# A change to a kernel

A Trainium2 kernel in Tile. Each change is traced through the code before it is run; then its result is given, and at the end why.

## The inputs

From the reference program:

~~~python
D_MODEL = 1024
BATCH = 1
SEQ = 1024
DEPTH = 2
N_MIXERS = 2
RMS_EPS = 1e-6
LN_EPS = 1e-5
GMLP_EXPAND = 2
GMLP_WIDTH = GMLP_EXPAND * D_MODEL
GMLP_CHUNK = 128
GMLP_GROUPS = 8
GMLP_GROUP_WIDTH = GMLP_WIDTH // GMLP_GROUPS
HEAD_DIM = 64
HEADS_PER_GROUP = D_MODEL // HEAD_DIM
DILATED_GROUPS = ((128, 1), (512, 4), (2048, 16))
N_DIL_GROUPS = len(DILATED_GROUPS)
ATTN_WIDTH = HEADS_PER_GROUP * HEAD_DIM
ATTN_BLOCK = 128
ROPE_THETA = 10000.0
N_A_LAYERS = (DEPTH + 1) // 2
N_B_LAYERS = DEPTH // 2
kernel_name = "hybrid_gmlp_dilated_attn_trunk"
_drawn_inputs = setup_inputs
def setup_inputs(seed: int = 0) -> dict:
    key = jax.random.key(seed)
    ks = jax.random.split(key, 12)
    D = D_MODEL
    x = jax.random.normal(ks[0], (BATCH, SEQ, D), jnp.float32)
    norm_pre = 1.0 + 0.05 * jax.random.normal(ks[1], (DEPTH, D), jnp.float32)
    norm_post = 1.0 + 0.05 * jax.random.normal(ks[2], (DEPTH, D), jnp.float32)
    a_w_in = jax.random.normal(ks[3], (N_A_LAYERS, D, 3 * GMLP_WIDTH), jnp.float32) * D ** -0.5
    a_ln_g = 1.0 + 0.05 * jax.random.normal(ks[4], (N_A_LAYERS, GMLP_WIDTH), jnp.float32)
    a_ln_b = 0.02 * jax.random.normal(ks[5], (N_A_LAYERS, GMLP_WIDTH), jnp.float32)
    a_w_s = jax.random.normal(ks[6], (N_A_LAYERS, GMLP_GROUPS, GMLP_CHUNK, GMLP_CHUNK), jnp.float32) * GMLP_CHUNK ** -0.5
    a_b_s = 1.0 + 0.1 * jax.random.normal(ks[7], (N_A_LAYERS, GMLP_GROUPS, GMLP_CHUNK), jnp.float32)
    a_w_out = jax.random.normal(ks[8], (N_A_LAYERS, GMLP_WIDTH, D), jnp.float32) * GMLP_WIDTH ** -0.5
    b_w_in = jax.random.normal(ks[9], (N_B_LAYERS, D, N_DIL_GROUPS * 3 * ATTN_WIDTH + ATTN_WIDTH), jnp.float32) * D ** -0.5
    b_w_out = jax.random.normal(ks[10], (N_B_LAYERS, ATTN_WIDTH, D), jnp.float32) * ATTN_WIDTH ** -0.5
    return {"x": x, "norm_pre": norm_pre, "norm_post": norm_post,
            "a_w_in": a_w_in, "a_ln_g": a_ln_g, "a_ln_b": a_ln_b, "a_w_s": a_w_s,
            "a_b_s": a_b_s, "a_w_out": a_w_out, "b_w_in": b_w_in, "b_w_out": b_w_out}
def setup_inputs(seed=0):
    import zlib
    import numpy as np
    out = dict(_drawn_inputs(seed))
    spreads = {}
    factors = {'a_ln_b': 5.168}
    for name, (base, spread) in spreads.items():
        noise = np.random.default_rng([zlib.crc32(name.encode()), seed]).standard_normal(out[name].shape)
        drawn = base * np.exp(spread * noise) if base else spread * noise
        out[name] = __import__('jax').numpy.asarray(drawn.astype(out[name].dtype))
    for name, factor in factors.items():
        out[name] = (out[name] * factor).astype(out[name].dtype)
    return out
~~~

## The kernel

This version passes the check below.

~~~python
from collections import deque
from contextlib import ExitStack
import concourse.bass as bass
import concourse.tile as tile
from concourse import mybir
from concourse._compat import with_exitstack
from concourse.masks import make_identity
F32 = mybir.dt.float32
F32R = mybir.dt.float32r
AF = mybir.ActivationFunctionType
ALU = mybir.AluOpType
P = 128
T = 1024
D = 1024
NT = T // P
NK = D // P
GW = 2048
NG = 8
HD = 64
DILS = (1, 4, 8)
RATE = 0.55
WAIT = 8
RMS_EPS = 1e-6
LN_EPS = 1e-5
@with_exitstack
def trunk_kernel(
    ctx: ExitStack,
    tc: tile.TileContext,
    x: bass.AP,
    gpre: bass.AP,
    gpost: bass.AP,
    wv: bass.AP,
    wuz: bass.AP,
    lng: bass.AP,
    lnb: bass.AP,
    wst: bass.AP,
    bsp: bass.AP,
    woa: bass.AP,
    wb: bass.AP,
    wob: bass.AP,
    cosd: bass.AP,
    sind: bass.AP,
    maskd: bass.AP,
    mask2d: bass.AP,
    out: bass.AP,
):
    nc = tc.nc
    const = ctx.enter_context(tc.tile_pool(name="const", bufs=1))
    hpool = ctx.enter_context(tc.tile_pool(name="hpool", bufs=1))
    wp = ctx.enter_context(tc.tile_pool(name="wp", bufs=1))
    dram = ctx.enter_context(tc.tile_pool(name="dram", bufs=1, space=bass.MemoryType.DRAM))
    ps = ctx.enter_context(tc.tile_pool(name="ps", bufs=1, space=bass.MemoryType.PSUM))
    ident = const.tile([P, P], F32, name="ident")
    make_identity(nc, ident)
    nhalf = const.tile([P, 8], F32, name="nhalf")
    nc.vector.memset(nhalf, -0.5)
    x1d = dram.tile([T, D], F32, name="x1d")
    vd = [dram.tile([T, 256], F32, name=f"vd{g}") for g in range(NG)]
    yad = [dram.tile([P, T], F32, name=f"yad{c}") for c in range(16)]
    ybd = [dram.tile([P, T], F32, name=f"ybd{c}") for c in range(6)]
    od = [[dram.tile([3, T, 132], F32, name=f"od{q}_{pr}") for pr in range(2)] for q in range(4)]
    PSB = {"mm": 4, "s": 2, "t": 2}
    def psum(tag, shape, name):
        return ps.tile(shape, F32, tag=tag, bufs=PSB[tag], name=name)
    def mm3(pso, l_hi, l_lo, r_hi, r_lo, start, stop):
        nc.tensor.matmul(out=pso, lhsT=l_hi, rhs=r_hi, start=start, stop=False)
        nc.tensor.matmul(out=pso, lhsT=l_hi, rhs=r_lo, start=False, stop=False)
        nc.tensor.matmul(out=pso, lhsT=l_lo, rhs=r_hi, start=False, stop=stop)
    def add(out, a, b, eng=None):
        (eng or nc.vector).tensor_tensor(out=out, in0=a, in1=b, op=ALU.add)
    def sub(out, a, b, eng=None):
        (eng or nc.vector).tensor_tensor(out=out, in0=a, in1=b, op=ALU.subtract)
    def mul(out, a, b, eng=None):
        (eng or nc.vector).tensor_tensor(out=out, in0=a, in1=b, op=ALU.mult)
    def split(hi, lo, src):
        nc.scalar.copy(out=hi, in_=src)
        sub(lo, src, hi.bitcast(F32))
    def rstd_of(pool, sq, name):
        ms = pool.tile([P, 1], F32, tag="ms", name=f"ms_{name}", bufs=4)
        add(ms, sq[:, 0:1], sq[:, 1:2])
        nc.vector.tensor_scalar(out=ms, in0=ms, scalar1=1.0 / D, scalar2=RMS_EPS, op0=ALU.mult, op1=ALU.add)
        r = pool.tile([P, 1], F32, tag="rstd", name=f"rstd_{name}", bufs=4)
        nc.gpsimd.tensor_tensor(out=r, in0=ms, in1=nhalf[:, 0:1], op=ALU.pow)
        return r
    def squares(pool, sq, dh, src, name):
        junk = pool.tile([P, 512], F32, tag="junk", bufs=1, name=f"jk_{name}_{dh}")
        nc.scalar.activation(out=junk, in_=src, func=AF.Square, accum_out=sq[:, dh:dh + 1])
    def new_ops(name):
        his, los = {}, {}
        for i in range(1, 8):
            his[i] = hpool.tile([P, 4, 512], F32R, tag=f"ohi{i}", name=f"{name}_hi{i}")
            los[i] = hpool.tile([P, 4, 512], F32R, tag=f"olo{i}", name=f"{name}_lo{i}")
        return his, los
    flip = [0]
    def put_op(ops, i, a, t, name):
        flip[0] ^= 1
        pt = psum("s" if flip[0] else "t", [P, 4, P], f"pt_{name}_{i}")
        for j in range(4):
            nc.tensor.transpose(out=pt[:, j, :], in_=a[:, j * P:(j + 1) * P], identity=ident)
        split(ops[0][i][:, :, t * P:(t + 1) * P], ops[1][i][:, :, t * P:(t + 1) * P], pt)
    def put_top(ops, h0, t, name):
        put_op(ops, 1, h0[:, 0:512], t, name)
        put_op(ops, 2, h0[:, 512:1024], t, name)
    def put_rest(pool, ops, h0, h1, t, name):
        s = pool.tile([P, 4, 512], F32, tag="sums", bufs=1, name=f"sums_{name}")
        add(s[:, 0], h1[:, 0:512], h1[:, 512:1024])
        sub(s[:, 1], s[:, 0], h0[:, 0:512], nc.gpsimd)
        sub(s[:, 2], h0[:, 0:512], h1[:, 0:512], nc.gpsimd)
        sub(s[:, 3], h0[:, 512:1024], s[:, 1], nc.gpsimd)
        for i, a in ((4, h1[:, 512:1024]), (5, s[:, 0]), (6, s[:, 1]), (7, s[:, 2]), (3, s[:, 3])):
            put_op(ops, i, a, t, name)
    def norm_rows(pool, h, xt, gb, name):
        sq = pool.tile([P, 2], F32, tag="sqn", name=f"sqn_{name}", bufs=4)
        for dh in range(2):
            squares(pool, sq, dh, xt[:, dh * 512:dh * 512 + 512], name)
        r = rstd_of(pool, sq, name)
        nc.vector.scalar_tensor_tensor(out=h, in0=xt, scalar=r, in1=gb, op0=ALU.mult, op1=ALU.mult)
    def wtile(pool, tag, shape, dt, name):
        return pool.tile(shape, dt, tag=tag, bufs=WBUF[id(pool)][tag], name=name)
    WBUF = {id(wp): {"wraw": 5, "wt": 3, "whi": 4, "wlo": 4}}
    NORMAL = (1, 6, 2, 7, 5, 4, 3)
    EARLY = (1, 2, 4, 5, 6, 7, 3)
    def wprep(pool, src, shape, order, name):
        b = []
        for j in range(4):
            w = wtile(pool, "wraw", shape, F32, f"wb{j}_{name}")
            nc.sync.dma_start(out=w, in_=src(j))
            b.append(w)
        b11, b12, b21, b22 = b
        t1, t2, t4 = (wtile(pool, "wt", shape, F32, f"wt{j}_{name}") for j in (1, 2, 4))
        sub(t1, b12, b11, nc.gpsimd)
        sub(t2, b22, t1, nc.gpsimd)
        sub(b12, b22, b12, nc.gpsimd)
        sub(t4, b21, t2, nc.gpsimd)
        raws = {1: b11, 6: t2, 2: b21, 7: b12, 5: t1, 4: t4, 3: b22}
        def get(i):
            hi = wtile(pool, "whi", shape, F32R, f"whi{i}_{name}")
            lo = wtile(pool, "wlo", shape, F32R, f"wlo{i}_{name}")
            split(hi, lo, raws[i])
            return hi, lo
        return {i: get(i) for i in order}
    def seven(product, order, tags, NH, new, out, name, consume):
        J = range(NH)
        n = 0
        ms = {}
        def news(nm):
            return [new(f"{nm}_{j}_{name}") for j in J]
        for i in order:
            p = [psum(tags[n % 4], [P, 512], f"p{i}{j}_{name}") for j in J]
            n += 1
            yield from product(i, p)
            early = order is EARLY
            if i == 1:
                m1 = news("m1")
                for j in J:
                    nc.scalar.copy(out=m1[j], in_=p[j])
            elif i == 2:
                c = out(0, 0) or (news("c11") if early else m1)
                for j in J:
                    add(c[j], p[j], m1[j])
                consume(0, 0, c)
            elif i == 6:
                u2 = m1 if early else news("u2")
                for j in J:
                    add(u2[j], p[j], m1[j])
                if early:
                    u4 = news("u4")
                    for j in J:
                        add(u4[j], u2[j], m5[j], nc.gpsimd)
            elif i == 7:
                u3 = u2 if early else news("u3")
                for j in J:
                    add(u3[j], p[j], u2[j])
                if early:
                    for j in J:
                        add(m5[j], u3[j], m5[j], nc.gpsimd)
                        add(m4[j], u3[j], m4[j], nc.gpsimd)
                    consume(1, 1, m5)
                    consume(1, 0, m4)
            elif i == 5:
                m5 = out(1, 1) or news("m5")
                for j in J:
                    nc.scalar.copy(out=m5[j], in_=p[j])
                if not early:
                    u4 = u2
                    for j in J:
                        add(u4[j], u2[j], m5[j], nc.gpsimd)
                        add(m5[j], u3[j], m5[j], nc.gpsimd)
                    consume(1, 1, m5)
            elif i == 4:
                if early:
                    m4 = out(1, 0) or news("m4")
                    for j in J:
                        nc.scalar.copy(out=m4[j], in_=p[j])
                else:
                    c = out(1, 0) or u3
                    for j in J:
                        add(c[j], p[j], u3[j])
                    consume(1, 0, c)
            else:
                c = out(0, 1) or u4
                for j in J:
                    add(c[j], p[j], u4[j])
                consume(0, 1, c)
    def proj_t(src, ops, new, name, consume, out=lambda th, ct: None, order=NORMAL):
        w = wprep(wp, lambda j: src[:, j], [P, 4, P], order, name)
        def product(i, pp):
            whi, wlo = w[i]
            for k in range(4):
                mm3(pp[0], whi[:, k, :], wlo[:, k, :], ops[0][i][:, k, :], ops[1][i][:, k, :], k == 0, k == 3)
                yield
        def outs(th, ct):
            o = out(th, ct)
            return None if o is None else [o]
        yield from seven(product, order, ("mm",) * 4, 1, new, outs, name, lambda th, ct, a: consume(th, ct, a[0]))
    def run(gen):
        for _ in gen:
            pass
    actx = ExitStack()
    stp = actx.enter_context(tc.tile_pool(name="stp", bufs=1, reuse_waits="tile"))
    stats = stp.tile([P, NT, NG, 6], F32, name="stats")
    mv = stp.tile([P, NT, 2], F32, name="mv")
    lrs = stp.tile([P, NT], F32, name="lrs")
    lms = stp.tile([P, NT], F32, name="lms")
    WK = 6
    aops = new_ops("a")
    with ExitStack() as vctx:
        vp = vctx.enter_context(tc.tile_pool(name="vp", bufs=1, reuse_waits="tile"))
        WBUF[id(vp)] = {"wraw": 4, "wt": 3, "whi": 2, "wlo": 2}
        sp = vctx.enter_context(tc.tile_pool(name="sp", bufs=1, reuse_waits="tile"))
        g0b = sp.tile([P, D], F32, name="g0b")
        hh = {}
        for t in (0, 1, 2, 3, 4, 5, 6, 7):
            xt = sp.tile([P, D], F32, tag="wk", bufs=WK, name=f"x_{t}")
            nc.sync.dma_start(out=xt, in_=x[t * P:(t + 1) * P, :])
            if t == 0:
                nc.sync.dma_start(out=g0b, in_=gpre[0].partition_broadcast(P))
            norm_rows(sp, xt, xt, g0b, f"a{t}")
            hh[t] = xt
            if t < 4:
                put_top(aops, hh[t], t, f"a{t}")
            else:
                put_rest(sp, aops, hh[t - 4], hh[t], t - 4, f"a{t - 4}")
        for cv in range(4):
            order = EARLY if cv == 0 else NORMAL
            wk = [wprep(pool, lambda j, kh=kh: wv[cv, kh, :, j], [P, 2, 256], order, f"v{cv}{kh}") for kh, pool in enumerate((wp, vp))]
            def product(i, pp):
                for j in range(2):
                    for jj in range(2):
                        ts = slice((2 * j + jj) * P, (2 * j + jj + 1) * P)
                        for k in range(4):
                            whi, wlo = wk[k // 2][i]
                            mm3(pp[j][:, jj * 256:jj * 256 + 256], aops[0][i][:, k, ts], aops[1][i][:, k, ts], whi[:, k % 2, :], wlo[:, k % 2, :], k == 0, k == 3)
                        yield
            def newv(n):
                return vp.tile([P, 512], F32, tag="vu", bufs=8, name=f"v_{n}")
            def consume(th, nh, aps):
                g = 2 * cv + nh
                for j in range(2):
                    o = aps[j]
                    nc.scalar.activation(out=o, in_=o, func=AF.Gelu)
                    for jj in range(2):
                        t = 4 * th + 2 * j + jj
                        nc.vector.bn_stats(out=stats[:, t, g, :], in_=o[:, jj * 256:jj * 256 + 256])
                    r0 = (4 * th + 2 * j) * P
                    nc.sync.dma_start(out=vd[g][r0:r0 + 2 * P, :].rearrange("(b p) c -> p b c", p=P), in_=o.rearrange("p (b c) -> p b c", c=256))
            run(seven(product, order, ("mm", "mm", "s", "t"), 2, newv, lambda th, nh: None, f"v{cv}", consume))
    for t in range(NT):
        nc.vector.bn_aggr(out=mv[:, t, :], in_=stats[:, t, :, :])
    nc.vector.tensor_scalar(out=lms, in0=mv[:, :, 1], scalar1=LN_EPS, scalar2=None, op0=ALU.add)
    nc.gpsimd.tensor_tensor(out=lrs, in0=lms, in1=nhalf, op=ALU.pow)
    yp = actx.enter_context(tc.tile_pool(name="yp", bufs=1, reuse_waits="tile"))
    with ExitStack() as uctx:
        ap = uctx.enter_context(tc.tile_pool(name="ap", bufs=1, reuse_waits="tile"))
        for g in range(NG):
            def newa(n):
                return ap.tile([P, 512], F32, tag="u", bufs=13, name=f"a_{n}")
            v = ap.tile([P, NT, 256], F32, tag="v", bufs=2, name=f"v{g}")
            nc.sync.dma_start(out=v, in_=vd[g].rearrange("(b p) c -> p b c", p=P))
            lgb = ap.tile([P, 256], F32, tag="lgb", bufs=2, name=f"lgb{g}")
            lbb = ap.tile([P, 256], F32, tag="lbb", bufs=2, name=f"lbb{g}")
            nc.sync.dma_start(out=lgb, in_=lng[g].partition_broadcast(P))
            nc.sync.dma_start(out=lbb, in_=lnb[g].partition_broadcast(P))
            ws = ap.tile([P, P], F32, tag="ws", bufs=2, name=f"ws{g}")
            nc.sync.dma_start(out=ws, in_=wst[g])
            nc.gpsimd.affine_select(out=ws, in_=ws, pattern=[[1, P]], compare_op=ALU.is_ge, fill=0.0, base=0, channel_multiplier=-1)
            bb = ap.tile([P, P], F32, tag="bb", bufs=2, name=f"bb{g}")
            nc.sync.dma_start(out=bb, in_=bsp[g].partition_broadcast(P))
            us = {}
            def u_out(th, ct, o):
                nc.scalar.activation(out=o, in_=o, func=AF.Gelu)
                us[th, ct] = o
            run(proj_t(wuz[2 * g], aops, newa, f"u{g}", u_out))
            for t in range(NT):
                nc.vector.tensor_scalar(out=v[:, t, :], in0=v[:, t, :], scalar1=mv[:, t, 0:1], scalar2=lrs[:, t:t + 1], op0=ALU.subtract, op1=ALU.mult)
            mul(v, v, lgb.unsqueeze(1).broadcast_to([P, NT, 256]))
            add(v, v, lbb.unsqueeze(1).broadcast_to([P, NT, 256]))
            def z_out(th, ct, sz):
                nc.scalar.activation(out=sz, in_=sz, func=AF.Silu)
                psv = psum("s", [P, 4, P], f"psv_{g}_{ct}_{th}")
                for j in range(4):
                    nc.tensor.matmul(out=psv[:, j, :], lhsT=v[:, 4 * th + j, ct * P:ct * P + P], rhs=ws, start=True, stop=True)
                sv = newa(f"sv_{g}_{ct}_{th}")
                add(sv.rearrange("p (n t) -> p n t", t=P), psv, bb.unsqueeze(1).broadcast_to([P, 4, P]))
                mul(sz, sz, us[th, ct], nc.gpsimd)
                mul(sv, sv, sz)
                nc.sync.dma_start(out=yad[2 * g + ct][:, th * 512:th * 512 + 512], in_=sv)
            run(proj_t(wuz[2 * g + 1], aops, newa, f"z{g}", z_out))
    WK = 9
    bops = new_ops("b")
    with ExitStack() as octx:
        op = octx.enter_context(tc.tile_pool(name="op", bufs=1, reuse_waits="tile"))
        gpb = op.tile([P, D], F32, name="gpb")
        nc.sync.dma_start(out=gpb, in_=gpost[0].partition_broadcast(P))
        g1b = op.tile([P, D], F32, name="g1b")
        nc.sync.dma_start(out=g1b, in_=gpre[1].partition_broadcast(P))
        yts, sq2, hs = {}, {}, {}
        def wout_unit(tiles, dh):
            nm = f"{dh}_{tiles[0]}_{len(tiles)}"
            ds_ = slice(dh * 512, dh * 512 + 512)
            nt = len(tiles) // 2
            po = {}
            for t in tiles:
                po[t] = psum("mm", [P, 512], f"po_{dh}_{t}")
                if t not in yts:
                    yts[t] = op.tile([P, D], F32, tag="wk", bufs=WK, name=f"yt_{t}")
                    sq2[t] = op.tile([P, 2], F32, tag="sq2", bufs=8, name=f"sq2_{t}")
            for c in range(16):
                wr = wtile(wp, "wraw", [P, 512], F32, f"wr_{nm}_{c}")
                nc.sync.dma_start(out=wr, in_=woa[c, dh])
                oh = wtile(wp, "whi", [P, 512], F32R, f"oh_{nm}_{c}")
                ol = wtile(wp, "wlo", [P, 512], F32R, f"ol_{nm}_{c}")
                split(oh, ol, wr)
                yr = yp.tile([P, 2, nt, P], F32, tag="yr", bufs=4, name=f"yr_{nm}_{c}")
                t0 = tiles[0] * P
                nc.sync.dma_start(out=yr.rearrange("p h n t -> p h (n t)"), in_=yad[c].rearrange("p (h t) -> p h t", h=2)[:, :, t0:t0 + nt * P])
                yh = yp.tile([P, 2 * nt, P], F32R, tag="yh", bufs=3, name=f"yh_{nm}_{c}")
                yl = yp.tile([P, 2 * nt, P], F32R, tag="yl", bufs=3, name=f"yl_{nm}_{c}")
                split(yh, yl, yr.rearrange("p h n t -> p (h n) t"))
                for n, t in enumerate(tiles):
                    mm3(po[t], yh[:, n, :], yl[:, n, :], oh, ol, c == 0, c == 15)
            for t in tiles:
                nc.vector.tensor_copy(out=yts[t][:, ds_], in_=po[t])
                squares(op, sq2[t], dh, po[t], f"o{t}")
        def post(t):
            r = rstd_of(op, sq2[t], f"pa_{t}")
            xt = op.tile([P, D], F32, tag="wk", bufs=WK, name=f"xr_{t}")
            nc.sync.dma_start(out=xt, in_=x[t * P:(t + 1) * P, :])
            nc.vector.scalar_tensor_tensor(out=yts[t], in0=yts[t], scalar=r, in1=gpb, op0=ALU.mult, op1=ALU.mult)
            add(xt, xt, yts[t])
            nc.sync.dma_start(out=x1d[t * P:(t + 1) * P, :], in_=xt)
            norm_rows(op, yts[t], xt, g1b, f"b{t}")
            hs[t] = yts[t]
            if t < 4:
                put_top(bops, hs[t], t, f"b{t}")
            else:
                put_rest(op, bops, hs[t - 4], hs[t], t - 4, f"b{t - 4}")
        wout_unit((0, 1, 4, 5), 0)
        wout_unit((0, 1, 4, 5), 1)
        for t in (0, 4, 1, 5):
            post(t)
        wout_unit((2, 3, 6, 7), 0)
        wout_unit((2, 6), 1)
        post(2)
        post(6)
        wout_unit((3, 7), 1)
        post(3)
        post(7)
    actx.close()
    bctx = ExitStack()
    bp = bctx.enter_context(tc.tile_pool(name="bp", bufs=1, reuse_waits="tile"))
    def toks(a, g, b0, nb):
        if g == 0:
            return a[:, b0 * P:(b0 + nb) * P]
        if g == 1:
            n = b0 % 2
            return a.rearrange("p (l r) -> p r l", r=4)[:, b0 // 2, n * P:(n + nb) * P]
        return a.rearrange("p (l r) -> p r l", r=8)[:, b0, :]
    cos_t = bp.tile([P, T], F32, name="cos_t")
    sin_t = bp.tile([P, T], F32, name="sin_t")
    mask = bp.tile([P, 256], F32, name="mask")
    mask2 = bp.tile([P, P], F32, name="mask2")
    nc.sync.dma_start(out=cos_t, in_=cosd)
    nc.sync.dma_start(out=sin_t, in_=sind)
    nc.sync.dma_start(out=mask, in_=maskd)
    nc.sync.dma_start(out=mask2, in_=mask2d)
    def newb(n):
        return bp.tile([P, 512], F32, tag="u", bufs=10, name=f"b_{n}")
    def qk_tile(n):
        return bp.tile([P, T], F32, tag="qk", bufs=5, name=n)
    VS, QK, SZ = {}, {}, {}
    YL = {}
    def v_chunk(q, g, order=NORMAL):
        vts = [qk_tile(f"vt_{q}_{g}_{pr}") for pr in range(2)]
        yield from proj_t(wb[q * 10 + g * 3], bops, newb, f"bv{q}{g}", lambda th, ct, o: None,
                          lambda th, ct: vts[ct][:, th * 512:th * 512 + 512], order)
        for pr in range(2):
            V = bp.tile([P, 8, 2, 65], F32, tag="V", bufs=3, name=f"V_{q}_{g}_{pr}")
            nc.gpsimd.memset(V[:, :, :, 64:65], 1.0)
            for b4 in range(2):
                pt = psum("t", [P, 4, P], f"pvt_{q}_{g}_{pr}_{b4}")
                for j in range(4):
                    nc.tensor.transpose(out=pt[:, j, :], in_=toks(vts[pr], g, 4 * b4 + j, 1), identity=ident)
                nc.scalar.copy(out=V[:, 4 * b4:4 * b4 + 4, :, 0:64], in_=pt.rearrange("p j (h d) -> p j h d", d=64))
                yield
            VS[q, g, pr] = V
    def qk_chunk(q, g, pr):
        nm = f"{q}_{g}_{pr}"
        Qt = qk_tile(f"Q_{nm}")
        Kt = qk_tile(f"K_{nm}")
        got = {}
        def qk_out(th, xy, a):
            ts = slice(th * 512, th * 512 + 512)
            c = newb(f"c{xy}{th}_{nm}")
            mul(c, a, cos_t[:, ts])
            mul(a, a, sin_t[:, ts])
            got[th, xy] = (c, a)
            if (th, 1 - xy) not in got:
                return
            xc, xs = got[th, 0]
            yc, ys = got[th, 1]
            sub(xc, xc, ys)
            add(yc, yc, xs)
            for i, (dst, o) in enumerate(((Qt, 0), (Qt, 64), (Kt, 0), (Kt, 64))):
                nc.sync.dma_start(out=dst[o:o + 32, ts], in_=xc[32 * i:32 * i + 32, :])
                nc.sync.dma_start(out=dst[o + 32:o + 64, ts], in_=yc[32 * i:32 * i + 32, :])
        yield from proj_t(wb[q * 10 + g * 3 + 1 + pr], bops, newb, f"bqk{nm}", qk_out)
        QK[q, g, pr] = (Qt, Kt)
    def z_chunk(q):
        def z_out(th, ct, o):
            nc.scalar.activation(out=o, in_=o, func=AF.Silu)
            SZ[q, th, ct] = o
        yield from proj_t(wb[q * 10 + 9], bops, newb, f"bz{q}", z_out)
    def attention(q, g, pr):
        nm = f"{q}_{g}_{pr}"
        V = VS[q, g, pr]
        Qt, Kt = QK[q, g, pr]
        its = [(b4, b2, hh) for b4 in range(2) for b2 in range(2) for hh in range(2)]
        Ot, S, PTs = {}, {}, {}
        def prev_of(b):
            return (g == 0 and b > 0) or (g == 1 and b % 2 == 1)
        def scores(it):
            b4, b2, hh = it
            nn = f"{nm}_{b4}_{b2}_{hh}"
            hs_ = slice(64 * hh, 64 * hh + 64)
            if b4 not in Ot:
                Ot[b4] = bp.tile([P, 4, 2, 66], F32, tag="O", bufs=2, name=f"O_{nm}_{b4}")
            O = Ot[b4]
            pss = psum("s", [P, 2, 256], f"s_{nn}")
            St = bp.tile([P, 2, 256], F32, tag="St", bufs=2, name=f"St_{nn}")
            S[it] = St
            for j in range(2):
                bl = 2 * b2 + j
                b = 4 * b4 + bl
                prev = prev_of(b)
                o0 = 0 if prev else P
                nc.tensor.matmul(out=pss[:, j, o0:256], lhsT=toks(Qt[hs_, :], g, b, 1), rhs=toks(Kt[hs_, :], g, b - prev, 1 + prev), start=True, stop=True)
            for j in range(2):
                bl = 2 * b2 + j
                o0 = 0 if prev_of(4 * b4 + bl) else P
                mk = mask[:, o0:256] if g < 2 else mask2
                nc.vector.tensor_tensor_reduce(
                    out=St[:, j, o0:256], in0=pss[:, j, o0:256], in1=mk, scale=-0.125, scalar=3.0e38,
                    op0=ALU.add, op1=ALU.min, accum_out=O[:, bl, hh, 65:66])
                nc.scalar.activation(out=St[:, j, o0:256], in_=St[:, j, o0:256], func=AF.Exp, scale=-1.0, bias=O[:, bl, hh, 65:66])
        def transp(it):
            b4, b2, hh = it
            nn = f"{nm}_{b4}_{b2}_{hh}"
            St = S.pop(it)
            pT = psum("t", [P, 4, P], f"pT_{nn}")
            PT = bp.tile([P, 4, P], F32, tag="PT", bufs=2, name=f"PT_{nn}")
            PTs[it] = PT
            which = []
            for j in range(2):
                for kk in range(2):
                    if kk == 0 and not prev_of(4 * b4 + 2 * b2 + j):
                        continue
                    which.append(2 * j + kk)
                    nc.tensor.transpose(out=pT[:, 2 * j + kk, :], in_=St[:, j, kk * P:(kk + 1) * P], identity=ident)
            if which == [1, 3]:
                nc.scalar.copy(out=PT.rearrange("p (j k) i -> p j k i", k=2)[:, :, 1], in_=pT.rearrange("p (j k) i -> p j k i", k=2)[:, :, 1])
            else:
                nc.scalar.copy(out=PT[:, which[0]:4], in_=pT[:, which[0]:4])
        def values(it):
            b4, b2, hh = it
            nn = f"{nm}_{b4}_{b2}_{hh}"
            PT = PTs.pop(it)
            po = psum("t", [P, 2, 65], f"po_{nn}")
            for j in range(2):
                b = 4 * b4 + 2 * b2 + j
                prev = prev_of(b)
                if prev:
                    nc.tensor.matmul(out=po[:, j, :], lhsT=PT[:, 2 * j, :], rhs=V[:, b - 1, hh, :], start=True, stop=False)
                nc.tensor.matmul(out=po[:, j, :], lhsT=PT[:, 2 * j + 1, :], rhs=V[:, b, hh, :], start=not prev, stop=True)
            O = Ot[b4]
            nc.vector.tensor_copy(out=O[:, 2 * b2:2 * b2 + 2, hh, 0:65], in_=po)
            if (b2, hh) != (1, 1):
                return
            dv = od[q][pr][g]
            ov = O.rearrange("p b h w -> p b (h w)")
            if g == 0:
                nc.sync.dma_start(out=dv.rearrange("(b i) w -> i b w", i=P)[:, 4 * b4:4 * b4 + 4, :], in_=ov)
            elif g == 1:
                d4 = dv.rearrange("(n i r) w -> i r n w", i=P, r=4)
                o4 = ov.rearrange("p (r n) w -> p r n w", n=2)
                for n in range(2):
                    nc.sync.dma_start(out=d4[:, 2 * b4:2 * b4 + 2, n, :], in_=o4[:, :, n, :])
            else:
                nc.sync.dma_start(out=dv.rearrange("(i b) w -> i b w", b=8)[:, 4 * b4:4 * b4 + 4, :], in_=ov)
        n = len(its)
        for s in range(n + 2):
            if s >= 2:
                values(its[s - 2])
            if 1 <= s <= n:
                transp(its[s - 1])
            if s < n:
                scores(its[s])
            yield
    def merge(q, pr):
        pend = []
        def finish(b2, o):
            nm = f"{q}_{pr}_{b2}"
            th, w = b2 // 2, b2 % 2
            pt = psum("t", [P, 2, P], f"pot_{nm}")
            for j in range(2):
                nc.tensor.transpose(out=pt[:, j, :], in_=o[:, j * P:(j + 1) * P], identity=ident)
            sz = SZ[q, th, pr][:, w * 256:w * 256 + 256]
            mul(sz, pt.rearrange("p j i -> p (j i)"), sz)
            if w == 0:
                return
            c = 2 * q + pr
            full = SZ[q, th, pr]
            ts = slice(th * 512, th * 512 + 512)
            if q < 3:
                nc.sync.dma_start(out=ybd[c][:, ts], in_=full)
            else:
                split(YL[c][:, 0, ts], YL[c][:, 1, ts], full)
        for b2 in range(4):
            nm = f"{q}_{pr}_{b2}"
            mg = bp.tile([P, 3, 2, 132], F32, tag="mg", bufs=1, name=f"mg_{nm}")
            for g in range(3):
                nc.sync.dma_start(out=mg[:, g], in_=od[q][pr][g].rearrange("(b i) w -> i b w", i=P)[:, 2 * b2:2 * b2 + 2, :])
            mw = mg.rearrange("p g b (h w) -> p g (b h) w", w=66)
            sm = mw[:, :, :, 64]
            nmx = mw[:, :, :, 65]
            m = bp.tile([P, 4], F32, tag="m", bufs=2, name=f"m_{nm}")
            e = bp.tile([P, 3, 4], F32, tag="e", bufs=2, name=f"e_{nm}")
            nc.vector.tensor_tensor(out=m, in0=nmx[:, 0], in1=nmx[:, 1], op=ALU.min)
            nc.vector.tensor_tensor(out=m, in0=m, in1=nmx[:, 2], op=ALU.min)
            sub(e, m.unsqueeze(1).broadcast_to([P, 3, 4]), nmx)
            nc.scalar.activation(out=e, in_=e, func=AF.Exp)
            mul(sm, sm, e)
            add(m, sm[:, 0], sm[:, 1])
            add(m, m, sm[:, 2])
            nc.vector.reciprocal(out=m, in_=m)
            mul(e, e, m.unsqueeze(1).broadcast_to([P, 3, 4]))
            om = mw[:, :, :, 0:64].rearrange("p g b d -> p (g b) d")
            mul(om, om, e.rearrange("p g b -> p (g b)").unsqueeze(2).broadcast_to([P, 12, 64]))
            o = bp.tile([P, 256], F32, tag="o", bufs=1, name=f"o_{nm}")
            o3 = o.rearrange("p (b d) -> p b d", d=64)
            add(o3, mw[:, 0, :, 0:64], mw[:, 1, :, 0:64])
            add(o3, o3, mw[:, 2, :, 0:64])
            pend.append((b2, o))
            yield
            if len(pend) > 1:
                finish(*pend.pop(0))
            yield
        yield
        yield
        finish(*pend.pop(0))
        yield
    side = deque()
    credit = [0.0]
    now = [0]
    def later(gen, wait=0):
        side.append((now[0] + wait, gen))
    def step_side(force=False):
        while side:
            at, gen = side[0]
            if at > now[0] and not force:
                return False
            try:
                next(gen)
                return True
            except StopIteration:
                side.popleft()
        return False
    def drive(gen):
        for _ in gen:
            now[0] += 1
            credit[0] = min(credit[0] + RATE, 2.0)
            if credit[0] >= 1.0:
                credit[0] -= 1.0
                step_side()
    for q in range(4):
        for g in range(3):
            drive(v_chunk(q, g, EARLY if q == 0 and g == 0 else NORMAL))
            if g == 0 and q > 0:
                later(merge(q - 1, 0))
                later(merge(q - 1, 1))
            for pr in range(2):
                drive(qk_chunk(q, g, pr))
                later(attention(q, g, pr), WAIT)
        drive(z_chunk(q))
    for c in (6, 7):
        YL[c] = hpool.tile([P, 2, T], F32R, tag=("ohi1", "olo1")[c - 6], name=f"yl{c}")
    while step_side(True):
        pass
    for pr in range(2):
        run(merge(3, pr))
    htags = [f"o{w}{i}" for i in NORMAL[1:] for w in ("hi", "lo")]
    for c in range(6):
        YL[c] = hpool.tile([P, 2, T], F32R, tag=htags[2 * c], name=f"yl{c}")
        for th in range(2):
            ts = slice(th * 512, th * 512 + 512)
            yr = wtile(wp, "wt", [P, 512], F32, f"byr_{c}_{th}")
            nc.sync.dma_start(out=yr, in_=ybd[c][:, ts])
            split(YL[c][:, 0, ts], YL[c][:, 1, ts], yr)
    bctx.close()
    cctx = ExitStack()
    cp = cctx.enter_context(tc.tile_pool(name="cp", bufs=1, reuse_waits="tile"))
    WO = []
    for c in range(8):
        if c < 6:
            w = hpool.tile([P, 2, D], F32R, tag=htags[2 * c + 1], name=f"wo{c}")
        else:
            w = cp.tile([P, 2, D], F32R, tag="wo", bufs=2, name=f"wo{c}")
        WO.append(w)
        for dh in range(2):
            wr = wtile(wp, "wraw", [P, 512], F32, f"bwr_{c}_{dh}")
            nc.sync.dma_start(out=wr, in_=wob[c, dh])
            split(w[:, 0, dh * 512:dh * 512 + 512], w[:, 1, dh * 512:dh * 512 + 512], wr)
    gqb = cp.tile([P, D], F32, name="gqb")
    nc.sync.dma_start(out=gqb, in_=gpost[1].partition_broadcast(P))
    for t in range(NT):
        tsl = slice(t * P, (t + 1) * P)
        xt = cp.tile([P, D], F32, tag="xr", bufs=3, name=f"bxr_{t}")
        nc.sync.dma_start(out=xt, in_=x1d[tsl, :])
        po = [psum("mm", [P, 512], f"bpo_{t}_{dh}") for dh in range(2)]
        for c in range(8):
            for dh in range(2):
                ds_ = slice(dh * 512, dh * 512 + 512)
                mm3(po[dh], YL[c][:, 0, tsl], YL[c][:, 1, tsl], WO[c][:, 0, ds_], WO[c][:, 1, ds_], c == 0, c == 7)
        yt = cp.tile([P, D], F32, tag="yt", bufs=3, name=f"byt_{t}")
        sq = cp.tile([P, 2], F32, tag="sq2", bufs=4, name=f"bsq2_{t}")
        for dh in range(2):
            ds_ = slice(dh * 512, dh * 512 + 512)
            squares(cp, sq, dh, po[dh], f"bo{t}")
            mul(yt[:, ds_], po[dh], gqb[:, ds_])
        r = rstd_of(cp, sq, f"pb_{t}")
        nc.vector.scalar_tensor_tensor(out=xt, in0=yt, scalar=r, in1=xt, op0=ALU.mult, op1=ALU.add)
        nc.sync.dma_start(out=out[tsl, :], in_=xt)
    cctx.close()
def _consts(np):
    inv = (1.0 / (np.float32(10000.0) ** (np.arange(0, HD, 2, dtype=np.float32) / np.float32(HD)))).astype(np.float32)
    ang = (np.arange(T, dtype=np.float32)[:, None] * inv[None, :]).astype(np.float32)
    cos = np.ascontiguousarray(np.tile(np.cos(ang).astype(np.float32).T, (4, 1)))
    sin = np.ascontiguousarray(np.tile(np.sin(ang).astype(np.float32).T, (4, 1)))
    neg = np.float32(-1.0e30)
    i = np.arange(P)[:, None]
    j = np.arange(2 * P)[None, :]
    rel = P + i - j
    mask = np.where((rel >= 0) & (rel <= P), np.float32(0.0), neg).astype(np.float32)
    j2 = np.arange(P)[None, :]
    mask2 = np.where((i % 2 == j2 % 2) & (j2 <= i), np.float32(0.0), neg).astype(np.float32)
    return cos, sin, mask, mask2
def kernel(x, norm_pre, norm_post, a_w_in, a_ln_g, a_ln_b, a_w_s, a_b_s, a_w_out, b_w_in, b_w_out):
    import numpy as np
    import concourse.bacc as _bacc
    from concourse.bass_utils import run_bass_kernel_spmd as _run
    c = np.ascontiguousarray
    xs = c(np.asarray(x)[0])
    def blocks(w, n):
        return w.reshape(2, 4, P, 2, n).transpose(2, 0, 3, 1, 4).reshape(P, 4, 4, n)
    aw = np.asarray(a_w_in)[0]
    wv = np.stack([blocks(aw[:, GW + 512 * i:GW + 512 * i + 512], 256) for i in range(4)])
    wv = wv.reshape(4, P, 4, 2, 2, 256).transpose(0, 3, 1, 2, 4, 5)
    wuz = np.stack([blocks(aw[:, o + 256 * g:o + 256 * g + 256], P) for g in range(NG) for o in (0, 2 * GW)])
    wst = c(np.asarray(a_w_s)[0].transpose(0, 2, 1))
    woa = np.asarray(a_w_out)[0].reshape(16, P, 2, 512).transpose(0, 2, 1, 3)
    bw = np.asarray(b_w_in)[0]
    cols = []
    for q in range(4):
        for g in range(3):
            b0 = g * 3072
            cols.append(b0 + 2048 + q * 256 + np.arange(256))
            for pr in range(2):
                hA = (4 * q + 2 * pr) * HD
                hB = hA + HD
                r32 = np.arange(32)
                base = [b0 + hA, b0 + hB, b0 + 1024 + hA, b0 + 1024 + hB]
                cols.append(np.concatenate([o + r32 for o in base] + [o + 32 + r32 for o in base]))
        cols.append(9216 + q * 256 + np.arange(256))
    wb = np.stack([blocks(bw[:, cc], P) for cc in cols])
    wob = np.asarray(b_w_out)[0].reshape(8, P, 2, 512).transpose(0, 2, 1, 3)
    cos, sin, mask, mask2 = _consts(np)
    ins = [
        ("x", xs),
        ("gpre", c(np.asarray(norm_pre))),
        ("gpost", c(np.asarray(norm_post))),
        ("wv", c(wv)),
        ("wuz", c(wuz)),
        ("lng", c(np.asarray(a_ln_g)[0].reshape(NG, 256))),
        ("lnb", c(np.asarray(a_ln_b)[0].reshape(NG, 256))),
        ("wst", wst),
        ("bsp", c(np.asarray(a_b_s)[0])),
        ("woa", c(woa)),
        ("wb", c(wb)),
        ("wob", c(wob)),
        ("cosd", cos),
        ("sind", sin),
        ("maskd", mask),
        ("mask2d", mask2),
    ]
    nc = _bacc.Bacc("TRN2", target_bir_lowering=False, num_devices=1, dynamic_dma_scratch_size=1024)
    arrays, args = {}, []
    for name, a in ins:
        arrays[f"in_{name}_dram"] = a
        args.append(nc.dram_tensor(f"in_{name}_dram", a.shape, mybir.dt.from_np(a.dtype), kind="ExternalInput").ap())
    args.append(nc.dram_tensor("out_0_dram", (T, D), F32, kind="ExternalOutput").ap())
    with tile.TileContext(nc, schedule_with_timeline_sim=True) as tc:
        trunk_kernel(tc, *args)
    r = _run(nc, [arrays], core_ids=[0])
    return r.results[0]["out_0_dram"].reshape(1, T, D)
~~~

## The check

Each version is built for the chip and then run in the instruction-level simulator with its race detector on. The run must end, and the outputs must be finite and agree with the reference within bounds. A version can fail by a data race, a semaphore race, a deadlock, NaN or inf, wrong values, a read of memory that it has not written, or a refusal by the build. The simulator fills memory that was never written with NaN and refuses most reads of bytes that still belong to an earlier tile. Tile gives a tile its slot at its first write; tiles of one tag take their slots in the order in which the code first writes them, while other ready work may be reordered; a deadlock over slots is found when the kernel is built.

## Change 1, to the kernel above

~~~diff
--- before.py
+++ after.py
@@ -18,8 +18,8 @@
 NG = 8
 HD = 64
 DILS = (1, 4, 8)
-RATE = 0.55
-WAIT = 8
+RATE = 0.45
+WAIT = 14
 RMS_EPS = 1e-6
 LN_EPS = 1e-5
 @with_exitstack
@@ -718,7 +718,7 @@
         arrays[f"in_{name}_dram"] = a
         args.append(nc.dram_tensor(f"in_{name}_dram", a.shape, mybir.dt.from_np(a.dtype), kind="ExternalInput").ap())
     args.append(nc.dram_tensor("out_0_dram", (T, D), F32, kind="ExternalOutput").ap())
-    with tile.TileContext(nc, schedule_with_timeline_sim=True) as tc:
+    with tile.TileContext(nc) as tc:
         trunk_kernel(tc, *args)
     r = _run(nc, [arrays], core_ids=[0])
     return r.results[0]["out_0_dram"].reshape(1, T, D)
~~~

### Trace

1. Hunks in order.
   - `RATE = 0.55` becomes `0.45` and `WAIT = 8` becomes `14`. Both are read only by `drive` and `later(attention(q, g, pr), WAIT)`. They shift where attention and merge code falls among the projection code, so they touch the order of first writes in PSUM tag `"t"`, which both sides share, and the lifetimes in `qk` (5), `V` (3) and `u` (10).
   - `tile.TileContext(nc)` loses `schedule_with_timeline_sim=True`. No shape, tag or operand changes.

2. Trips. `seven` yields 7 x 4 = 28 times per `proj_t`. `v_chunk` adds 4 (2 `pr` x 2 `b4`), making 32, and `qk_chunk` and `z_chunk` yield 28 each. One g is 88 main steps and one q is 3 x 88 + 28 = 292. `attention` yields 8 + 2 = 10 times, `merge` 8 + 3 = 11. A q with merges needs 60 + 22 = 82 side steps, while 292 x 0.45 is about 131. Backlog therefore cannot grow from q to q; only local peaks matter. Credit is spent even when `step_side` returns False, so idle time stores almost nothing.

3. Can a late attention close a cycle through `qk`? After g, Qa Ka Qb Kb are live. The next `vts[0]` takes the fifth slot, and `vts[1]` needs Qa or Ka freed by attention a. In NORMAL order `m5 = out(1, 1)` follows the 20th yield, so `vts[1]` is written at 88 + 20 = 108, counted from the start of g. Its transposes `pvt` for pr 1 start at 88 + 30 = 118 and take `"t"` slots. Were attention a's `pT` or `po` coded after those, they would queue behind `pvt`, which waits for `vts[1]`, which waits for attention a: a deadlock. So attention a must be coded before about 118.

4. Ordinary g (no merges): attention a is queued at 60 and eligible at 74. Ten steps at 0.45 take about 22, so it is out by about 98, before 108 and 118. Attention b is eligible at 102 and out by about 126. Its slots are next needed by the following Qb and Kb, written after 24 yields of the second qk chunk: 88 + 60 + 24 = 172. Both margins hold.

5. First g of q > 0: both merges are queued at 32, ahead of attention a. Is the deque empty by then? Attention b of the previous g 2 ends near 126, and that q ends at 116 on the same count, so it spills about 10 steps into the new q, well before 32. The merges take 22 / 0.45, about 49, ending near 81. Attention a starts there and ends near 104. With a step or two of phase this is still below 108 and 118. This is the tightest place, and it stays open by more than ten steps.

6. `V` has three slots. `V(g+1, 1)` needs `V(g, 0)`, released by the same attention a, coded by 104 at the latest against 118. `V(g+1, 0)` needs only attention b of g-1, long done.

7. `u` has ten slots and `SZ` holds four. A qk chunk reaches m1, c00, u4, u3, m5, c11, c01, seven tiles at product i = 4. Eleven exceeds ten, so does c01 wait for ever? It is coded near 32 + 24 = 56. Merge pr 0 calls `finish(1)` on its sixth step, near 46, and that frees `SZ[q-1, 0, 0]`. The merge takes no `u` tile and nothing from this qk chunk, and its `"t"` tiles precede the next `pvt`. The wait ends.

8. Names and data. Could a merge read `od` before it is written? `side` is first in, first out, so every attention of q-1 precedes its merges. `VS`, `QK` and `SZ` are filled before the generators that read them are queued. After the last z chunk attention b has a few steps left; `while step_side(True)` drains them before `run(merge(3, pr))`. `YL[6]` and `YL[7]` are first written in `finish`, after every projection read of `ohi1` and `olo1` is coded.

9. The scheduler flag. Its internals are not in the printed lines. Semaphores still come from tracked accesses, and first writes within a tag still follow the code, so a slot cycle depends on the code order traced above rather than on timing estimates. Part A's code order is untouched. Arithmetic is unchanged, since accumulation order within each matmul group is fixed by data dependences, and space is fixed by the pools.

10. Weighing: no fault was found. The riskiest place is `vts[1]` and its `pvt` in g 1 after a merge-laden g 0. It is closed by `later(attention(q, g, pr), WAIT)` draining near 104, before 118. The residual doubt is the unseen default scheduler. A pass is expected.

Verdict before the run: it passes the check (chance of passing: 88 in 100).

### Result

The version passed the check.

## Why change 1 passed

A near version deadlocked:

~~~text
DeadlockException: Deadlock detected!
Tile whi6_v00_495 (needed by I-497, InstTensorCopy from kernel.py::76) is waiting for a slot of tag 'whi' of pool 'wp' (bufs=4); all of that tag's slots are held by whi1_v00_479, whi2_v00_483, whi4_v00_487, whi5_v00_491.
If the tiles on a line above must be live at the same time, raise bufs= for their tag or give some of them another tag.
  line 721, in kernel: with tile.TileContext(nc, linearize=True) as tc:
~~~

From that version to this one:

~~~diff
--- before.py
+++ after.py
@@ -19,6 +19,6 @@
 HD = 64
 DILS = (1, 4, 8)
-RATE = 0.55
-WAIT = 8
+RATE = 0.45
+WAIT = 14
 RMS_EPS = 1e-6
 LN_EPS = 1e-5
@@ -719,5 +719,5 @@
         args.append(nc.dram_tensor(f"in_{name}_dram", a.shape, mybir.dt.from_np(a.dtype), kind="ExternalInput").ap())
     args.append(nc.dram_tensor("out_0_dram", (T, D), F32, kind="ExternalOutput").ap())
-    with tile.TileContext(nc, linearize=True) as tc:
+    with tile.TileContext(nc) as tc:
         trunk_kernel(tc, *args)
     r = _run(nc, [arrays], core_ids=[0])
~~~

The place where the near version broke is `wprep`. Its `return {i: get(i) for i in order}` codes all seven `split` calls before any product, while `whi` and `wlo` of `wp` have 4 slots each. For `cv == 0` the order is `EARLY` = (1, 2, 4, 5, 6, 7, 3), so the fifth tile, `whi6_v00`, needs the slot of `whi1_v00`. That slot is freed only by the matmuls of `product(1, ...)`, coded later, and they also need `whi1_v01` from the second `wprep`, coded later too.

The near version shows this: `whi6_v00_495` waits while tiles 1, 2, 4 and 5 hold the slots. Its `linearize=True`, to judge by its name and this message, forbids work coded later from passing the blocked copy, so the cycle is closed. With `tile.TileContext(nc)` ready work may be reordered: the split of `whi1_v01` and the first product go ahead, and tile 6 gets its slot. The passing kernel was protected the same way, since its flag did not linearize either.

The rule comes from the check's text, and the message fits it: first writes of one tag keep code order, other ready work may move. The tile that the message names belongs to the first gMLP projection, whose code reads neither `RATE` nor `WAIT`. For those two, the step counts leave attention a coded before `vts[1]` is needed.

On a chip. No chip run of this version is shown, and a pass in the simulator leaves that open.

The trace in hindsight. The counts of steps 2 to 8 stand on recount: 28, 32 and 28 yields, 88 per g, 292 per q, 82 side steps against about 131, `vts[1]` at 108, its `pvt` at 118, attention a out by about 104. They settle the `RATE` and `WAIT` hunk.

Step 9 is too broad in "a slot cycle depends on the code order traced above rather than on timing estimates": the same within-tag order deadlocks on `whi` once `linearize=True` stops later work from passing, so it also depends on the freedom to reorder. The run shown says nothing about timing estimates. Seven tiles against four slots in `wprep` were never counted. Step 9 rested on a guess about the default scheduler; the pass settles that doubt for this build. Step 10 names `vts[1]` as riskiest; the printed run shows a deadlock on `whi`, though under a flag that neither version of this change has.

To carry over. When a change alters how `TileContext` schedules, look for helpers that code more first writes of a tag than it has slots before the reads that free them; such code needs the scheduler to let later ready work go first.
